# A change to a kernel

A Trainium2 kernel in raw Bass. Each change is traced through the code before it is run; then its result is given, and at the end why.

## The inputs

From the reference program:

~~~python
D_MODEL = 1024
BATCH = 1
SEQ = 256
DEPTH = 1
D_MIX = D_MODEL
LRU_WIDTH = D_MIX // 4
LRU_BLOCKS = 4
LRU_CONV = 4
LRU_C = 8.0
HG_HEADS = 4
HG_DK = 64
HG_DV = 64
HG_CHUNK = 64
ATT_HEADS = 8
ATT_HD = 64
MOBA_BLOCK = 256
MOBA_TOPK = 3
Q_BLOCK = 64
D_FF = 4 * D_MODEL
EPS = 1e-6
NEG = -1e30
TINY = 1e-30
SPLITS = (LRU_WIDTH, LRU_WIDTH,
          HG_HEADS * HG_DK, HG_HEADS * HG_DK, HG_HEADS * HG_DV, HG_HEADS * HG_DV,
          ATT_HEADS * ATT_HD, ATT_HEADS * ATT_HD, ATT_HEADS * ATT_HD)
D_IN = sum(SPLITS)
D_OUT_CAT = LRU_WIDTH + HG_HEADS * HG_DV + ATT_HEADS * ATT_HD
GLA_HEADS = 4
GLA_DK = 128
GLA_DV = 256
GLA_RANK = 16
GLA_TAU = 16.0
GLA_CHUNK = 64
GLA_QK = GLA_HEADS * GLA_DK
GLA_V = GLA_HEADS * GLA_DV
SGU_GROUPS = 8
SGU_CH = D_MODEL // SGU_GROUPS
SGU_W = SGU_GROUPS * SGU_CH
SGU_CHUNK = 128
PEER_HEADS = 8
PEER_NKEYS = 128
PEER_NEXP = PEER_NKEYS * PEER_NKEYS
PEER_DQ = 256
PEER_TOPK = 16
PEER_BLOCK = 128
IN_WIDTH = sum(IN_SIZES)
def setup_inputs(seed=0):
    out = dict(first_inputs(seed))
    for name, value in second_inputs(seed + 1).items():
        if name != "x":
            out[name + "_2"] = value
    return out
def setup_inputs(seed=0):
    import zlib
    import numpy as np
    out = dict(_drawn_inputs(seed))
    spreads = {}
    factors = {'lru_ba': 8.0,
     'lru_bx': 8.0,
     'hg_norm_w': 4.724,
     'lru_out_norm': 2.936,
     'b_ada_2': 4.011,
     'norm1_w_2': 8.0,
     'b_alpha_2': 8.0,
     'gla_norm_w_2': 8.0,
     'sgu_ln_w_2': 8.0,
     'sgu_ln_b_2': 8.0,
     'sgu_b_2': 8.0,
     'norm2_w_2': 8.0,
     'peer_w_q_2': 8.0,
     'peer_keys1_2': 8.0,
     'peer_keys2_2': 8.0,
     'peer_down_2': 8.0,
     'peer_up_2': 8.0,
     'final_norm_w_2': 2.818}
    for name, (base, spread) in spreads.items():
        noise = np.random.default_rng([zlib.crc32(name.encode()), seed]).standard_normal(out[name].shape)
        drawn = base * np.exp(spread * noise) if base else spread * noise
        out[name] = __import__('jax').numpy.asarray(drawn.astype(out[name].dtype))
    for name, factor in factors.items():
        out[name] = (out[name] * factor).astype(out[name].dtype)
    return out
~~~

## The kernel

This version passes the check below. Parts that the changes do not touch are left out, as marked.

~~~python
import concourse.bass as bass
from concourse import mybir
from concourse.alu_op_type import AluOpType as ALU
from contextlib import ExitStack
import numpy as np
F32 = mybir.dt.float32
F32R = mybir.dt.float32r
U32 = mybir.dt.uint32
BF16 = mybir.dt.bfloat16
ACT = mybir.ActivationFunctionType
AX = mybir.AxisListType
P = 128
D = 1024
T = 256
TT = T // P
KC = D // P
# ... lines 17 to 19 left out
R = 4
# ... lines 21 to 24 left out
T_WOUT = T_IN_QK + N_IN_F
T_FFN = T_WOUT + N_WOUT
T_IN2_F = T_FFN + 2 * N_FFN
T_IN2_M = T_IN2_F + N_IN2_F
T_WOUT2 = T_IN2_M + N_IN2_M
# ... lines 30 to 35 left out
ADA_FIRST = 40
ADA_IN_FFN = 9
GROUPS = ["mix_T", "in_M", "y_T", "wout", "mlp_T", "ffn", "in2_T", "m_sv", "m_su", "m_v", "m_r",
          "m_ga", "m_gb", "merged_T", "wout2", "wq_T", "peer"]
TRANSPOSES = ["mix_T", "y_T", "mlp_T", "in2_T", "merged_T", "wq_T"]
READ_OUT = {"in_M": "in_m", "wout": "x1_done", "ffn": "x2_done", "m_v": "v_out", "m_r": "r_out",
            "m_ga": "ga_out", "m_gb": "gb_out", "m_su": "su_out", "m_sv": "sv_out", "wout2": "x3_done"}
def acc_freed(group, bank):
    before = GROUPS[:GROUPS.index(group)]
    if not before or group == "peer":
# ... lines 46 to 50 left out
    last = before[-1]
    if last == "in2_T":
        return (("xg_out", 1), ("xg_out", 2), ("qk_out", 7), ("qk_out", 8))[bank]
# ... lines 54 to 64 left out
def acc_filled(group, bank):
    before = GROUPS[:GROUPS.index(group)]
    n = sum(4 if g in TRANSPOSES else 3 for g in before) + bank + 1
# ... lines 68 to 105 left out
    def sync(self):
        self.eng.wait_ge(self.sem, self.n)
def build(nc, x, stream, ada, cols, rows, lru_w, hgmask, causal, alibi, iota, walr, wup, sguw, keys, out):
    ctx = ExitStack()
    with ctx:
# ... lines 111 to 113 left out
        def S(name):
            if name not in sems:
                sems[name] = ctx.enter_context(nc.semaphore(name))
            return sems[name]
# ... lines 118 to 120 left out
        xhl = sb("xhl", [P, 2, KC, T], F32R)
        xh, xl = xhl[:, 0], xhl[:, 1]
        ua = sb("ua", [P, 2, T])
        uh = sb("uh", [P, 2, T], F32R)
        ul = sb("ul", [P, 2, T], F32R)
# ... lines 126 to 150 left out
        xg = take(2048, KC, T)
        tmp = take(1024)
        ones = take(128)
# ... lines 154 to 181 left out
        mv, mr, mga, mgb, msu, msv = (take(2048, TT, D) for _ in range(6))
        t1, t2, t3, tG = (take(1024, 4, T) for _ in range(4))
# ... lines 184 to 195 left out
        sgw = take(1024, 8, P)
        caus = take(128)
        wal = take(128, KC, 16)
        wupt = t1.rearrange("p a b -> p (a b)")[0:16, 0:512]
        alT = t1.rearrange("p a b -> p (a b)")[0:16, 512:768]
# ... lines 201 to 230 left out
        bank = [ctx.enter_context(nc.psum_tensor(f"bank{i}", [P, 512], F32)) for i in range(8)]
# ... lines 232 to 245 left out
        hi_done, lo_done, tile_used = S("hi_done"), S("lo_done"), S("tile_used")
# ... lines 247 to 250 left out
        def _(sp):
            def tile(slot, row, free):
                if free is not None:
                    sp.wait_ge(lo_done, free)
                sp.dma_start(raw[:, slot, :], stream[bass.ds(row, P), :]).then_inc(raw_full[slot], 16)
# ... lines 256 to 275 left out
            for n in range(R, T_FFN):
# ... lines 277 to 283 left out
            for n in range(T_FFN, T_FFN + 10):
                tile(n % R, n * P, n - R + 1)
                if n % 2 == 0:
                    ada_tile((n - T_FFN) // 2 + 2 * R + 2)
            first = T_FFN + 10
# ... lines 289 to 303 left out
            sp.dma_start(sgw.rearrange("p a b -> p (a b)"), sguw).then_inc(S("consts2_in"), 16)
# ... lines 305 to 351 left out
        def _(pool):
            def lo(slot, count):
                pool.wait_ge(hi_done, count)
                nc.gpsimd.tensor_tensor(wlo[:, slot, :], raw[:, slot, :], whi[:, slot, :].bitcast(F32),
                                        ALU.subtract).then_inc(lo_done, 1)
# ... lines 357 to 366 left out
            def root(sem, count, total, dst, scale):
                pool.wait_ge(sem, count)
# ... lines 369 to 373 left out
            nc.gpsimd.memset(ones, 1.0).then_inc(S("ones_set"), 1)
# ... lines 375 to 392 left out
            los(T_IN2_F + R - 1, T_IN2_M + 8 + R - 1)
            root(S("squares"), squared("sgv"), s_(SS["sgv"]), rs("sgv"), 1.0 / D)
            los(T_IN2_M + 8 + R - 1, T_IN2_M + 40 + R - 1)
            root(S("gla_ss"), 8, gss, grs, 1.0 / 256)
            los(T_IN2_M + 40 + R - 1, T_WQ + 1)
# ... lines 398 to 419 left out
        def _(act):
            def hi(slot, group, used):
                act.wait_ge(raw_full[slot], group * 16 + 16)
                if used is not None:
                    act.wait_ge(tile_used, used)
                nc.scalar.activation(whi[:, slot, :], raw[:, slot, :], ACT.Copy).then_inc(hi_done, 1)
# ... lines 426 to 437 left out
            def sums(src, tt, n, scratch, dst, done):
                nc.scalar.activation(scratch[:, tt, 0:n], src, ACT.Square, accum_out=dst[:, tt:tt + 1])\
# ... lines 440 to 492 left out
            nc.scalar.activation(bank[1][:, :].rearrange("p (a b) -> p a b", a=2), zF[:, 2:4, :], ACT.Square)\
# ... lines 494 to 524 left out
            nc.scalar.activation(bank[0][:, :].rearrange("p (a b) -> p a b", a=2), lb_, ACT.Square)\
# ... lines 526 to 574 left out
            act.wait_ge(tile_used, T_WOUT)
# ... lines 576 to 579 left out
            head_exp(6)
            head_exp(7)
            head_pT(6)
            upper_of(T_WOUT + 4, T_WOUT + 5)
            head_pT(7)
            upper_of(T_WOUT + 5, T_WOUT + 6)
            for tt in range(TT):
                act.wait_ge(S("att_y"), tt + 1)
                act.wait_ge(S("squares"), squared("lru"))
                sums(y[:, tt, 512:1024], tt, 512, xn, s_(SS["att"]), S("squares"))
            for b in (2, 3):
                y_upper(b)
            upper_of(T_WOUT + R + 2, T_FFN + 2)
            upper_among("mlp_T", c_("mlp"), (0, 1))
            act.wait_ge(S("x1_done"), 3)
            sums(xres[:, 0, :], 0, D, xn, s_(SS["mlp"]), S("squares"))
            upper_of(T_FFN + 2, T_FFN + 3)
            upper_among("mlp_T", c_("mlp"), (2, 3))
# ... lines 598 to 622 stand in the diff
            over_z = zF.rearrange("p a b -> p (a b)")
            for tt in range(TT):
                act.wait_ge(S("x2_done"), 2 * tt + 2)
                sums(xres[:, tt, :], tt, D, over_xg, s_(SS["fin"]), S("squares"))
                for b in (2 * tt, 2 * tt + 1):
                    act.wait_ge(S("x2_weighted"), b + 1)
                    nc.scalar.activation(over_z[:, b * 512:(b + 1) * 512], bank[b][:, :], ACT.Square,
                                         accum_out=in2_sq[:, b:b + 1]).then_inc(S("in2_sq"), 1)
            for tt in range(TT):
                act.wait_ge(S("in2_sq"), 2 * tt + 2)
                act.wait_ge(S("roots"), rooted(f"in2{tt}"))
                nc.scalar.activation(xn[:, tt, 512:1024], bank[2 * tt + 1][:, :], ACT.Copy, scale=rs("n1", tt))\
                    .then_inc(S("in2_right"), 1)
            act.wait_ge(S("gain_set"), 1)
            upper_shifted("in2_T", gain[:, 0:8], mod[:, 0:8], 0, IN2_BANKS)
            upper_of(T_IN2_F + R - 1, T_IN2_F + R)
            def read_out(group, tiles_end, dst, func, sum_to=None):
                for b in range(4):
                    if b < 3:
                        act.wait_ge(acc_ready, acc_filled(group, b))
                    else:
                        act.wait_ge(tile_used, tiles_end)
# ... lines 645 to 650 left out
            his(T_IN2_F + R + 3, T_IN2_M + 8 + 3)
            read_out("m_sv", T_IN2_M + 8, msv, ACT.Gelu, st[:, 2 * SS["sgs"]:2 * SS["sgs"] + 4])
            act.wait_ge(S("sg_mean"), 1)
            for tt in range(TT):
                nc.scalar.activation(xn[:, tt, :], msv[:, tt, :], ACT.Square, bias=s_(SS["sgm"])[:, tt:tt + 1],
                                     accum_out=s_(SS["sgv"])[:, tt:tt + 1]).then_inc(S("squares"), 1)
            his(T_IN2_M + 8 + 3, T_IN2_M + 16 + 3)
            read_out("m_su", T_IN2_M + 16, msu, ACT.Gelu)
            act.wait_ge(S("z_abs"), 1)
            own(nc.scalar.activation(t1, t1, ACT.Exp, scale=-1.0))
            own.sync()
            nc.scalar.activation(t1, t1, ACT.Ln, bias=1.0).then_inc(S("z_ln"), 1)
            his(T_IN2_M + 16 + 3, T_IN2_M + 24 + 3)
            act.wait_ge(S("g_diff"), 1)
            nc.scalar.activation(t2, t1, ACT.Exp, scale=1.0 / 16)
            nc.scalar.activation(t3, t1, ACT.Exp, scale=-1.0 / 16).then_inc(S("g_dec"), 1)
            act.wait_ge(S("g_diffx"), 1)
            nc.scalar.activation(t1[:, :, 0:P], t1[:, :, 0:P], ACT.Exp, scale=-1.0 / 16)
            nc.scalar.activation(t1[:, :, P:T], tG[:, :, P:T], ACT.Exp, scale=1.0 / 16).then_inc(S("g_dec"), 1)
            his(T_IN2_M + 24 + 3, T_IN2_M + 32 + 3)
            act.wait_ge(S("r_out"), 4)
            nc.scalar.activation(xn, mr, ACT.Sigmoid).then_inc(S("r_sig"), 1)
            his(T_IN2_M + 32 + 3, T_IN2_M + 40 + 3)
            read_out("m_ga", T_IN2_M + 40, mga, ACT.Sigmoid)
            act.wait_ge(S("r_gated"), 1)
            act.wait_ge(S("gla_o"), 1)
            for tt in range(TT):
                for h in range(4):
                    nc.scalar.activation(xn[:, tt, h * T:(h + 1) * T],
                                         bank[4 + 2 * tt + h // 2][:, (h % 2) * T:(h % 2 + 1) * T], ACT.Square,
                                         accum_out=gss[:, 4 * tt + h:4 * tt + h + 1]).then_inc(S("gla_ss"), 1)
            upper_of(T_IN2_M + 40 + 3, T_WOUT2 + 2)
# ... lines 683 to 686 left out
            act.wait_ge(tile_used, T_IN2_M + 48)
# ... lines 688 to 694 left out
            for b in (2, 3):
                act.wait_ge(S("x3_done"), b + 1)
                half = slice((b % 2) * 512, (b % 2 + 1) * 512)
                nc.scalar.activation(xn[:, 1, half], xres[:, 1, half], ACT.Square, accum_out=in2_sq[:, b:b + 1])\
# ... lines 699 to 708 left out
            def expert_units(c, i):
                k = i * R if i is not None else 0
                if c < HALF:
                    act.wait_ge(tile_used, k + (T_PEER + c + 1))
# ... lines 713 to 732 left out
            def expert_upper(c, i, ahead=True):
                k = i * R if i is not None else 0
                if not (c < R and i is None):
                    act.wait_ge(tile_used, k + (T_UP + c + 1 - R))
# ... lines 737 to 757 left out
            for b in range(4):
                act.wait_ge(S("x4_done"), b + 1)
                at = (b // 2, slice((b % 2) * 512, (b % 2 + 1) * 512))
                nc.scalar.activation(last_sq[:, at[0], at[1]], xres[:, at[0], at[1]], ACT.Square,
# ... lines 762 to 766 left out
                        .then_inc(S("out_first"), 1)
            act.wait_ge(S("fin_weighted"), 4)
            act.wait_ge(S("roots"), rooted("last1"))
            nc.scalar.activation(fin_o[:, 1, 512:1024], fin_t[:, 1, 512:1024], ACT.Copy, scale=rs("out", 1))\
                .then_inc(S("out_right"), 1)
        @block.tensor
        def _(pe):
            def f_tile(slot, count, dst, turned=None, ks=range(KC)):
                pe.wait_ge(lo_done, count)
                for k in ks:
                    if turned and k % 2 == 0:
                        pe.wait_ge(S("turned_lo"), turn(turned, 4, k // 2 + 1))
                    h_, l_ = whi[:, slot, k * P:(k + 1) * P], wlo[:, slot, k * P:(k + 1) * P]
                    nc.tensor.matmul(dst, h_, xh[:, k, :], start=(k == 0), stop=False)
                    nc.tensor.matmul(dst, h_, xl[:, k, :], start=False, stop=False)
                    last = nc.tensor.matmul(dst, l_, xh[:, k, :], start=False, stop=(k == KC - 1))
                if KC - 1 in ks:
                    last.then_inc(tile_used, 1)
# ... lines 785 to 796 stand in the diff
                    if k < KC - 1:
                        nc.tensor.matmul(dst, h_, xhl[:, :, k, :], start=(k == 0), stop=False)
                        nc.tensor.matmul(dst[:, 0:T], l_, xh[:, k, :], start=False, stop=False)
                    else:
                        nc.tensor.matmul(dst[:, 0:T], l_, xh[:, k, :], start=False, stop=False)
                        nc.tensor.matmul(dst, h_, xhl[:, :, k, :], start=False, stop=True).then_inc(tile_used, 1)
            def m_tile(slot, count, ah, al, group=None, start=False, final=False, banks=range(4),
                       used=True):
                pe.wait_ge(lo_done, count)
                start = start or group is not None
                for b in banks:
                    tt, half = b // 2, b % 2
                    cs = slice(half * 512, (half + 1) * 512)
                    ts = slice(tt * P, (tt + 1) * P)
                    if group is not None:
                        name, n = acc_freed(group, b)
                        pe.wait_ge(S(name), n)
                    nc.tensor.matmul(bank[b][:, :], ah[:, ts], whi[:, slot, cs], start=start, stop=False)
                    nc.tensor.matmul(bank[b][:, :], ah[:, ts], wlo[:, slot, cs], start=False, stop=False)
                    last = nc.tensor.matmul(bank[b][:, :], al[:, ts], whi[:, slot, cs], start=False, stop=final)
                    if used and b == banks[-1]:
                        last.then_inc(tile_used, 1)
                    elif final:
                        last.then_inc(acc_ready, 1)
            def m_group(a, group, turned=None, before=lambda k: None, within={}):
                for k in range(KC):
                    before(k)
                    if turned and k % 2 == 0:
                        pe.wait_ge(S("turned_lo"), turn(turned, 4, k // 2 + 1))
                    def part(**kw):
                        m_tile((a + k) % R, a + k + 1, xh[:, k, :], xl[:, k, :], group if k == 0 else None,
                               final=(k == KC - 1), **kw)
                    if k in within:
                        part(banks=(0, 1), used=False)
                        within[k]()
                        part(banks=(2, 3))
                    else:
                        part()
            def m_group_by_banks(a, group, late, turned=None, before=lambda k: None, within={}, ahead=lambda b, k: None,
                                 order=range(4)):
                def tile(k, **kw):
                    m_tile((a + k) % R, a + k + 1, xh[:, k, :], xl[:, k, :], final=(k == KC - 1), **kw)
                for k in range(KC - late):
                    before(k)
                    if turned and k % 2 == 0:
                        pe.wait_ge(S("turned_lo"), turn(turned, 4, k // 2 + 1))
                    kw = dict(group=group if k == 0 else None)
                    if k in within:
                        tile(k, banks=(0, 1), used=False, **kw)
# ... lines 846 to 849 left out
                for b in order:
                    for k in range(KC - late, KC):
                        if turned and b == 0 and k % 2 == 0:
                            pe.wait_ge(S("turned_lo"), turn(turned, 4, k // 2 + 1))
                        ahead(b, k)
                        tile(k, banks=(b,), used=b == 3)
# ... lines 856 to 883 left out
            def keep_warm(n, dst):
                for _ in range(n):
                    nc.tensor.matmul(dst, uh[:, 0, 0:P], uh[:, :, :].rearrange("p a t -> p (a t)"), start=True, stop=True)
            def warm_up(n):
                pe.wait_ge(S("ones_set"), 1)
                for _ in range(n):
                    nc.tensor.matmul(bank[5][:, 0:P], ones, ones, start=True, stop=True)
# ... lines 891 to 912 left out
            def level_scores(n):
# ... lines 914 to 930 left out
                for c in range(2):
                    for tt in range(TT):
                        dst, at = (2 * tt + c) * P, tt * P
                        for a in range(0, P, 2 * h):
                            ks = slice(at + a, at + a + h)
                            qs = ks if h == P else slice(at + a + h, at + a + 2 * h)
                            to = slice(dst, dst + P) if h == P else slice(dst + a + h, dst + a + 2 * h)
                            for odd, ps in enumerate(sides):
                                last = nc.tensor.matmul(bank[4 + odd][a:a + h, to], hk[ps, c, ks], hq[ps, c, qs],
# ... lines 940 to 949 left out
            for n in range(N_IN_F):
                if n >= 2:
                    pe.wait_ge(S("in_f"), n - 1)
                if n == 1:
                    f_tile(n, n + 1, bank[5][:, 0:T], ks=range(KC // 2))
                    mix_row()
                    f_tile(n, n + 1, bank[5][:, 0:T], ks=range(KC // 2, KC))
                else:
                    f_tile(n % R, n + 1, bank[4 + n % 2][:, 0:T], None if n else "mix")
                if n == 4:
                    lru_gates()
            m_group(T_IN_M, "in_M",
                    before=lambda k: level_scores(k - 1) if k else None, within={KC - 1: lambda: level_scores(7)})
# ... lines 963 to 1024 left out
            def qk_tile(n):
# ... lines 1026 to 1029 left out
                f_tile(n % R, T_IN_QK + n + 1, bank[4 + n % 2][:, 0:T])
# ... lines 1031 to 1063 left out
            a_scores(7)
            def late_heads(k):
                if k == 1:
                    a_values(5)
                    a_turn(6)
                    a_turn(7)
                if k == 2:
                    a_values(6)
                    a_values(7)
            def att_turn():
                y_turn(2)
                y_turn(3)
            def x1_turn_first(b, k):
                if (b, k) in ((1, KC - 2), (1, KC - 1)):
                    turn_of("mlp_T", xres, "x1_done", k - (KC - 2), (0, 1))
            m_group_by_banks(T_WOUT, "wout", 2, "y", before=late_heads, within={3: att_turn}, ahead=x1_turn_first,
                             order=X1_ORDER)
            def x1_turn(n):
                if n == 0:
                    for tt in range(TT):
                        turn_of("mlp_T", xres, "x1_done", tt, (2, 3))
                else:
                    pe.wait_ge(S("ones_set"), 1)
                    for g in range(2):
                        ada_columns(g)
            def pairs(base, count, group, name, name_of_turn):
                def m_of(slot, count_, u, ready, **kw):
                    pe.wait_ge(S(name + "_lo"), ready)
                    m_tile(slot, count_, uh[:, u, :], ul[:, u, :], **kw)
                first_two(base, name_of_turn, x1_turn)
                m_of((base + 2) % R, base + 3, 0, 1, group=group)
# ... lines 1095 to 1108 stand in the diff
                    if tt == 0:
                        name, n = acc_freed("in2_T", b)
                        pe.wait_ge(S(name), n)
                    for j in range(2):
                        k = 2 * b + j
                        last = nc.tensor.transpose(bank[IN2_BANKS[b]][:, j * T + tt * P:j * T + (tt + 1) * P],
                                                   xn[:, tt, k * P:(k + 1) * P], ident[:, :])
                    if tt:
                        last.then_inc(acc_ready, 1)
            ada_row(8)
            ada_columns(6)
            keep_warm(3, bank[3][:, :])
            for n in range(2):
                f_tile_wide((T_IN2_F + n) % R, T_IN2_F + n + 1, bank[2 + n][:, :], None if n else "in2")
            ada_columns(7)
            for n in range(2, N_IN2_F):
                pe.wait_ge(S("qk_out"), n - 1)
                f_tile_wide((T_IN2_F + n) % R, T_IN2_F + n + 1, bank[2 + n % 2][:, :])
                if n == 3:
                    pe.wait_ge(S("mod_done"), 2)
                    ada_row(9)
            pe.wait_ge(S("gate1_done"), 2)
            pe.wait_ge(S("xg_out"), 4)
            pe.wait_ge(S("consts2_in"), 96)
            for k in range(KC):
                last = nc.tensor.matmul(bank[6][0:16, 0:T], wal[:, k, :], xg[:, k, :], start=(k == 0),
                                        stop=(k == KC - 1))
            last.then_inc(S("alr"), 1)
            m_group(T_IN2_M, "m_sv")
            pe.wait_ge(S("alr_out"), 1)
            for h in range(4):
                last = nc.tensor.matmul(bank[6 + h // 2][:, (h % 2) * T:(h % 2 + 1) * T], wupt[:, h * P:(h + 1) * P],
                                        alT, start=True, stop=True)
# ... lines 1142 to 1159 stand in the diff
                for h in range(4):
                    last = nc.tensor.matmul(bank[4 + tt][:, h * P:(h + 1) * P], t3[:, h, tt * P:(tt + 1) * P],
                                            t2[:, h, tt * P:(tt + 1) * P], start=True, stop=True)
                last.then_inc(S("g_sc"), 1)
            for h in range(4):
                last = nc.tensor.matmul(bank[6][:, h * P:(h + 1) * P], t1[:, h, 0:P], t1[:, h, P:T],
                                        start=True, stop=True)
            last.then_inc(S("g_sc"), 1)
            m_group(T_IN2_M + 32, "m_ga")
            pe.wait_ge(S("g_at"), 3)
            for tt in range(TT):
                for h in range(4):
                    dst = bank[4 + 2 * tt + h // 2][:, (h % 2) * T:(h % 2 + 1) * T]
                    last = nc.tensor.matmul(dst, AT[:, 4 * tt + h, :], mv[:, tt, h * T:(h + 1) * T],
                                            start=True, stop=(tt == 0))
                    if tt:
                        last = nc.tensor.matmul(dst, AT[:, 8 + h, :], mv[:, 0, h * T:(h + 1) * T],
                                                start=False, stop=True)
            last.then_inc(S("gla_o"), 1)
            m_group_by_banks(T_IN2_M + 40, "m_gb", 2)
# ... lines 1180 to 1184 left out
            m_group_by_banks(T_WOUT2, "wout2", 2, "merged", before=go_turn_rest)
# ... lines 1186 to 1188 left out
            keep_warm(4, bank[5][:, :])
            transposes("wq_T", "wq", xn, tts=(1,))
            keep_warm(8, bank[5][:, :])
            for n in range(2):
                f_tile_wide((T_WQ + n) % R, T_WQ + n + 1, bank[4 + n][:, :], None if n else "wq")
            for n in range(2, R):
                pe.wait_ge(S("pq_out"), n - 1)
                f_tile_wide((T_WQ + n) % R, T_WQ + n + 1, bank[4 + n % 2][:, :])
            with pe.Fori(0, N_WQ // R - 1) as i:
                for u in range(R):
                    pe.wait_ge(S("pq_out"), i * R + (R + u - 1))
                    f_tile_wide(u, i * R + (T_WQ + R + u + 1), bank[4 + u % 2][:, :])
# ... lines 1201 to 1211 left out
            def expert_f(c, i):
# ... lines 1213 to 1215 left out
                f_tile(c % R, k + (T_PEER + c + 1), bank[4 + c % 2][:, 0:T])
            def weights8(j, i):
                pe.wait_ge(S("onehot"), (i * 12 if i is not None else 0) + (2 * j + 2))
                pe.wait_ge(S("weighted"), (i * 6 if i is not None else 0) + max(2, j + 1))
                for t_ in range(8):
                    slot = (2 * j + t_ // 4) % 3
                    for part in range(3):
                        last = nc.tensor.matmul(bank[6 + j % 2][:, t_ * HALF:(t_ + 1) * HALF], oneB[slot][:, t_ % 4, :],
                                                oneA[:, slot, part, t_ % 4, :], start=(part == 0), stop=(part == 2))
# ... lines 1225 to 1240 left out
            def expert_f_wide(c, i):
                k = i * 12 if i is not None else 0
                pe.wait_ge(S("expert_act"), k + (c - 1))
                f_tile_wide(c % R, k + (T_PEER + c + 1), bank[4 + c % 2][:, :])
# ... lines 1245 to 1270 left out
            for b in range(4):
                for c in range(N_PEER - R + 1, N_PEER):
                    expert_m(c, None, final=(c == N_PEER - 1), banks=(b,), used=b == 3)
        @block.vector
        def _(v):
            own = Steps(v, S("dve_steps"))
            tst, tsc, ttt, stt = nc.vector.tensor_tensor, nc.vector.tensor_scalar, nc.vector.tensor_tensor, \
# ... lines 1278 to 1281 left out
            def turned(name, gains, first=0, banks=range(4), at=range(8)):
                for b in banks:
                    v.wait_ge(S("turned_hi"), turn(name, 4, b + 1))
                    if gains is None:
                        last = ttt(xl[:, 2 * b:2 * b + 2, :], bank[at[first + b]][:, :].rearrange("p (a t) -> p a t", a=2),
                                   xh[:, 2 * b:2 * b + 2, :].bitcast(F32), ALU.subtract)
                    else:
                        for j in range(2):
                            k = 2 * b + j
                            last = stt(xl[:, k, :], bank[b][:, j * T:(j + 1) * T], gains[:, k:k + 1],
                                       xh[:, k, :].bitcast(F32), ALU.mult, ALU.subtract)
                    last.then_inc(S("turned_lo"), 1)
            def turned_shifted(group, name, gains, shifts, at):
# ... lines 1295 to 1301 left out
                turned(name, None, at=at)
            def turned_among(name, gains, banks):
                for b in banks:
                    v.wait_ge(S("turned_hi"), turn(name, 4, b + 1))
                    for j in range(2):
                        k = 2 * b + j
                        last = stt(xl[:, k, :], bank[T_BANKS[b]][:, j * T:(j + 1) * T], gains[:, k:k + 1],
                                   xh[:, k, :].bitcast(F32), ALU.mult, ALU.subtract)
                    last.then_inc(S("turned_lo"), 1)
            def ada_tile(n):
                g, m = n // 4, n % 4
                acc_ = bank[7 if n < R else 6 if n < ADA_FIRST else 4][:, :]
                w_ = (adar if n < ADA_FIRST else adar2)[:, n % R, :]
# ... lines 1315 to 1319 left out
                for j in range(2):
                    k = 2 * m + j
                    src = w_[:, j * 512:(j + 1) * 512]
                    if k == 0:
                        ins = tsc(acc_, src, sil[:, 0:1], None, ALU.mult)
                    else:
                        ins = stt(ada_sum(g) if k == KC - 1 else acc_, src, sil[:, k:k + 1], acc_, ALU.mult, ALU.add)
# ... lines 1327 to 1336 left out
            def filled(group, b, tiles_end):
                if b < 3:
                    v.wait_ge(acc_ready, acc_filled(group, b))
                else:
                    v.wait_ge(tile_used, tiles_end)
            v.wait_ge(S("col_in"), 16)
            turned("mix", c_("mix"))
            stt(tiny[:, 0:2], c_("lam"), -1.0, c_("lam"), ALU.mult, ALU.max).then_inc(S("lam_abs"), 1)
# ... lines 1345 to 1347 left out
            def in_f(n):
                v.wait_ge(tile_used, n + 1 if n < N_IN_F else T_IN_QK + n - N_IN_F + 1)
                k = F_ORDER[n]
                d_, src = zF[:, k, :], bank[4 + n % 2][:, 0:T]
                stt(d_, src, 0.125 if k in (8, 9, 10, 11) else 1.0, mix_r, ALU.mult, ALU.mult)\
                    .then_inc(S("in_f"), 1)
            def chunks(a, n, dst, done):
                with v.Fori(0, n // 2) as i:
                    for u in range(2):
                        v.wait_ge(tile_used, i * 2 + (a + u + 1))
                        d_ = dst[:, bass.ds(i * 2 + u, 1), :]
                        src = bank[4 + u][:, :].rearrange("p (a b t) -> p a t b", a=1, b=2)
                        nc.vector.tensor_reduce(d_, src, AX.X, ALU.add).then_inc(done, 1)
# ... lines 1361 to 1368 left out
            def conv_tap(j):
                for c in range(2):
                    to = bank[1][:, c * T + 3 - j:(c + 1) * T]
                    last = stt(to, zF[:, c, 0:T - 3 + j], c_("convw", 4 * c + j), to, ALU.mult, ALU.add)
# ... lines 1373 to 1418 left out
            own(stt(acc, acc, 2.0, m, ALU.mult, ALU.add)); own.sync()
# ... lines 1420 to 1444 left out
            def level_up(h):
                halves_ = lambda t_: t_.rearrange("p (a two h) -> p a two h", two=2, h=h)
                t2 = tot(h).rearrange("p (a two) -> p a two", two=2)
                k0, q1 = halves_(hkf)[:, :, 0, :], halves_(hqf)[:, :, 1, :]
                own(ttt(k0, t2[:, :, 1:2].to_broadcast([P, 256 // h, h]), k0, ALU.mult))
                ttt(q1, t2[:, :, 0:1].to_broadcast([P, 256 // h, h]), q1, ALU.mult).then_inc(S("h_qk"), 1)
# ... lines 1451 to 1477 left out
            stt(lc, two(bank[0]), 1.0, lc, ALU.add, ALU.mult).then_inc(S("lru_m2"), 1)
# ... lines 1479 to 1483 left out
            def a_soft(h):
# ... lines 1485 to 1487 left out
                stt(sc[:, h % 2, :], ali, -2.0 ** -(h + 1), bank[2 if h < 6 else h - 2][:, 0:384], ALU.mult, ALU.subtract)\
                    .then_inc(S("a_raw"), 1)
                v.wait_ge(S("a_raw"), h + 1)
                for tt, (a, b) in enumerate(((0, 128), (128, 384))):
                    last = nc.vector.tensor_reduce(nmx[:, 2 * h + tt:2 * h + tt + 1], sc[:, h % 2, a:b], AX.X, ALU.min)
                last.then_inc(S("a_max"), 1)
            def y_lower(b):
                v.wait_ge(S("turned_hi"), turn("y", 4, b + 1))
                for j in range(2):
                    k = 2 * b + j
                    last = stt(xl[:, k, :], bank[Y_BANKS[b]][:, j * T:(j + 1) * T], c_("ygain", k),
                               xh[:, k, :].bitcast(F32), ALU.mult, ALU.subtract)
# ... lines 1500 to 1516 left out
            nc.vector.tensor_reduce(hss, h2.rearrange("p a (h e) -> p (a h) e", h=4), AX.X, ALU.add)\
# ... lines 1518 to 1521 left out
            own(stt(sg, sg, 1.0, zM[:, :, 256:512], ALU.add, ALU.mult)); own.sync()
            own(stt(yg, yg, 0.5, sg, ALU.mult, ALU.mult)); own.sync()
# ... lines 1524 to 1557 left out
            y_lower(3)
            for n in range(6, ADA_IN_FFN):
                ada_tile(n)
            def x_half(b):
                return xres[:, b // 2, (b % 2) * 512:(b % 2 + 1) * 512]
            def x1_add(n):
                filled("wout", n, T_FFN)
                b = X1_ORDER[n]
                ttt(x_half(b), x_half(b), bank[b][:, :], ALU.add).then_inc(S("x1_done"), 1)
            x1_add(0)
            x1_add(1)
            turned_among("mlp", c_("mlp"), (0,))
            x1_add(2)
            turned_among("mlp", c_("mlp"), (1,))
            x1_add(3)
            turned_among("mlp", c_("mlp"), (2, 3))
            v.wait_ge(S("squares"), squared("mlp"))
            inv = st[:, 2 * (RS_AT + SS["mlp"]):2 * (RS_AT + SS["mlp"]) + 2]
# ... lines 1576 to 1586 stand in the diff
            v.wait_ge(S("ffn_lo"), N_FFN)
            for half in range(2):
                own(nc.vector.tensor_copy(bank[4 + half][:, :], tmp[:, half * 512:(half + 1) * 512]))
            own.sync()
            both, small = s_(SS["sgm"]), s_(SS["sgv"])
            def x2_add(tt):
                for b in (2 * tt, 2 * tt + 1):
                    filled("ffn", b, T_IN2_F)
                    stt(x_half(b), bank[b][:, :], rs("mlp", tt), x_half(b), ALU.mult, ALU.add).then_inc(S("x2_done"), 1)
            def x2_weigh(tt):
                v.wait_ge(S("x2_done"), 2 * tt + 2)
                for b in (2 * tt, 2 * tt + 1):
                    ttt(bank[b][:, :], x_half(b), bank[4 + b % 2][:, :], ALU.mult).then_inc(S("x2_weighted"), 1)
            def both_squares(tt):
                v.wait_ge(S("squares"), squared("fin", tt + 1))
                own(tsc(small[:, tt:tt + 1], s_(SS["fin"])[:, tt:tt + 1], EPS / D, EPS * EPS, ALU.mult, ALU.add))
                v.wait_ge(S("in2_sq"), 2 * tt + 2)
                own(ttt(both[:, tt:tt + 1], in2_sq[:, 2 * tt:2 * tt + 1], in2_sq[:, 2 * tt + 1:2 * tt + 2], ALU.add))
                own.sync()
                stt(rs("n1", tt), both[:, tt:tt + 1], 1.0 / D, small[:, tt:tt + 1], ALU.mult, ALU.add)\
# ... lines 1607 to 1620 left out
            stt(gain[:, 0:8], mod[:, 8:16], 1.0, c_("n1"), ALU.add, ALU.mult).then_inc(S("gain_set"), 1)
# ... lines 1622 to 1624 left out
            def fin_scale(tt):
                stt(xres[:, tt, :], xres[:, tt, :], rs("fin", tt), tmp, ALU.mult, ALU.mult).then_inc(S("fin_done"), 1)
            def in2_f(n):
                v.wait_ge(tile_used, T_IN2_F + n + 1)
                nc.vector.tensor_reduce(qk[:, n, :], bank[2 + n % 2][:, :].rearrange("p (a t) -> p t a", a=2), AX.X,
# ... lines 1630 to 1637 left out
            for b in range(4):
                nc.vector.tensor_copy(xg[:, 2 * b:2 * b + 2, :],
                                      bank[IN2_BANKS[b]][:, :].rearrange("p (a t) -> p a t", a=2))\
                    .then_inc(S("xg_out"), 1)
# ... lines 1642 to 1645 left out
            stt(gain[:, 8:16], mod[:, 24:32], 1.0, c_("n2"), ALU.add, ALU.mult).then_inc(S("gain_set"), 1)
# ... lines 1647 to 1652 left out
                    filled(group, b, tiles_end)
                    nc.vector.tensor_copy(dst[:, b // 2, (b % 2) * 512:(b % 2 + 1) * 512], bank[b][:, :])\
                        .then_inc(S(done), 1)
            v.wait_ge(S("z_mm"), 1)
            for h in range(4):
                own(tsc(t2[:, h, :], bank[6 + h // 2][:, (h % 2) * T:(h % 2 + 1) * T], c_("balpha", h), None, ALU.add))
            own.sync()
            stt(t1, t2, -1.0, t2, ALU.mult, ALU.max).then_inc(S("z_abs"), 1)
            v.wait_ge(S("sv_out"), 4)
            sums = st[:, 2 * SS["sgs"]:2 * SS["sgs"] + 4].rearrange("p (a b) -> p a b", a=2)
            own(ttt(s_(SS["sgm"]).unsqueeze(2), sums[:, :, 0:1], sums[:, :, 1:2], ALU.add)); own.sync()
            tsc(s_(SS["sgm"]), s_(SS["sgm"]), -1.0 / D, None, ALU.mult).then_inc(S("sg_mean"), 1)
            v.wait_ge(S("consts2_in"), 96)
            ttt(sgw, sgw, caus.unsqueeze(1).to_broadcast([P, 8, P]), ALU.mult).then_inc(S("sgw_masked"), 1)
            v.wait_ge(S("roots"), rooted("sgv"))
            v.wait_ge(S("sg_mean"), 1)
            for tt in range(TT):
                own(stt(msv[:, tt, :], msv[:, tt, :], s_(SS["sgm"])[:, tt:tt + 1], rw[:, 0, :], ALU.add, ALU.mult))
# ... lines 1671 to 1681 stand in the diff
            read_out("m_v", T_IN2_M + 24, mv, "v_out")
            v.wait_ge(S("g_dec"), 1)
            ttt(t1[:, :, 0:P], tG[:, :, 0:P], tG[:, :, P - 1:P].to_broadcast([P, 4, P]), ALU.subtract)\
                .then_inc(S("g_diffx"), 1)
            stt(t2, t2, 128 ** -0.5, qk[:, 0:4, :], ALU.mult, ALU.mult)
            ttt(t3, t3, qk[:, 4:8, :], ALU.mult).then_inc(S("g_qk"), 1)
            v.wait_ge(S("g_dec"), 2)
            ttt(t1[:, :, 0:P], t1[:, :, 0:P], qk[:, 4:8, 0:P], ALU.mult)
            stt(t1[:, :, P:T], t1[:, :, P:T], 128 ** -0.5, qk[:, 0:4, P:T], ALU.mult, ALU.mult).then_inc(S("g_qk"), 1)
            for tt in range(TT):
                for g in range(8):
                    if g % 4 == 0:
                        v.wait_ge(S("sgu_mm"), 2 * tt + g // 4 + 1)
                    cs = slice(g * P, (g + 1) * P)
                    last = stt(msu[:, tt, cs], bank[4 + 2 * tt + g // 4][:, (g % 4) * P:(g % 4 + 1) * P],
                               c_("sgb", g), msu[:, tt, cs], ALU.add, ALU.mult)
                    if g % 4 == 3:
                        last.then_inc(S("sgu_done"), 1)
            read_out("m_r", T_IN2_M + 32, mr, "r_out")
# ... lines 1701 to 1714 left out
            for tt in range(TT):
                for h in range(4):
                    n = 4 * tt + h
                    last = stt(go[:, tt, h * T:(h + 1) * T], bank[4 + 2 * tt + h // 2][:, (h % 2) * T:(h % 2 + 1) * T],
# ... lines 1719 to 1727 left out
            turned("merged", None, first=4, banks=(0, 1))
# ... lines 1729 to 1732 left out
            turned("merged", None, first=4, banks=(2, 3))
# ... lines 1734 to 1787 left out
            ttt(tg, tv, tv[:, :, 0:1].to_broadcast([P, 16, 16]), ALU.subtract).then_inc(S("top_shift"), 1)
# ... lines 1789 to 1792 left out
            for tt in range(TT):
                ls = slice(8 * tt, 8 * tt + 8)
                e4 = eqs.rearrange("p (l k) n -> p l k n", l=8)
                for l in range(0, 8, 2):
                    hits = [bank[j][:, 0:8 * NPAIR].rearrange("p (k n) -> p k n", n=NPAIR) for j in range(4)]
                    for j in range(4):
                        ks = slice(8 * (j % 2), 8 * (j % 2) + 8)
                        own(ttt(hits[j], tpf[:, 8 * tt + l + j // 2, ks].unsqueeze(2).to_broadcast([P, 8, NPAIR]),
                                pairs_iota.unsqueeze(1).to_broadcast([P, 8, NPAIR]), ALU.is_equal))
                    own.sync()
                    for j in range(4):
                        ks = slice(8 * (j % 2), 8 * (j % 2) + 8)
                        own(ttt(e4[:, l + j // 2, ks], hits[j],
                                cidx[:, 8 * tt + l + j // 2, :].unsqueeze(1).to_broadcast([P, 8, NPAIR]), ALU.mult))
                    own.sync()
                own(nc.vector.tensor_reduce(tid[:, ls, :].rearrange("p a b -> p (a b)"), eqs, AX.X, ALU.add))
# ... lines 1809 to 1815 left out
            own(nc.vector.tensor_reduce(tsm, tg, AX.X, ALU.add)); own.sync()
# ... lines 1817 to 1820 left out
            own(ttt(rest, bank[7][:, 0:T], picks[:, 2, :], ALU.subtract)); own.sync()
            own(nc.vector.tensor_copy(picks[:, 3, :], rest)); own.sync()
            own(ttt(picks[:, 4, :], rest, picks[:, 3, :], ALU.subtract)); own.sync()
# ... lines 1824 to 1830 left out
            def onehots(half, q, i):
# ... lines 1832 to 1835 left out
                ts, slot = tokens(4, q, i), g % 3
                if g:
                    v.wait_ge(S("onehot"), k)
                bc = lambda s_, n: picks[:, s_, ts].unsqueeze(2).to_broadcast([P, 4, n])
# ... lines 1840 to 1844 left out
                ttt(oneB[slot], bc(1, P), counts.to_broadcast([P, 4, P]), ALU.is_equal)
                v.wait_ge(S("same"), k + 1)
                ttt(oneA[:, slot], same.unsqueeze(1).to_broadcast([P, 3, 4, HALF]),
                    picks[:, 2:5, ts].unsqueeze(3).to_broadcast([P, 3, 4, HALF]), ALU.mult).then_inc(S("onehot"), 1)
# ... lines 1849 to 1854 left out
            def lower(c, i, per=R):
                k = 0 if i is None else i * per
                v.wait_ge(S("u_hi"), k + (c + 1))
                ttt(xl[:, c % R, :], bank[5][:, 0:T], xh[:, c % R, :].bitcast(F32), ALU.subtract)\
                    .then_inc(S("u_lo"), 1)
            def summed(c, i):
                k = 0 if i is None else i * 12
                v.wait_ge(tile_used, k + (T_PEER + HALF + c + 1))
# ... lines 1863 to 1865 left out
                nc.vector.tensor_reduce(bank[1 + c % 2][:, 0:T], both_, AX.X, ALU.add).then_inc(S("expert_sum"), 1)
# ... lines 1867 to 1918 left out
def f_tiles(w):
    n = w.shape[1] // P
    return w.reshape(KC, P, n, P).transpose(2, 1, 0, 3).reshape(n, P, D)
# ... lines 1922 to 1928 left out
def kernel(**inputs):
# ... lines 1930 to 1937 left out
    tiles += list(np.concatenate([w_in[:, 1024:1536], w_in[:, 2560:3072]], 1).reshape(KC, P, D))
    tiles += in_f[N_IN_F:]
    tiles += list(a["w_out"][0].reshape(KC, P, D))
    tiles += interleave(f_tiles(a["w_ff1"][0]), a["w_ff2"][0].reshape(N_FFN, P, D))
    tiles += list(f_tiles(np.concatenate([q2, k2], 1)))
    for w in (sv, su, v2, r2, ga, gb):
        tiles += list(w.reshape(KC, P, D))
    tiles += list(a["w_out_2"][0].reshape(KC, P, D))
    tiles += list(f_tiles(a["peer_w_q_2"][0]))
    down = a["peer_down_2"][0].reshape(N_PEER, P, KC, P).transpose(0, 3, 2, 1).reshape(N_PEER, P, D)
# ... lines 1948 to 1969 left out
    arrays = {
# ... lines 1971 to 1978 left out
        "walr": alr.reshape(KC, P, 16).transpose(1, 0, 2).reshape(P, P),
# ... lines 1980 to 1992 left out
~~~

## The check

Each version is built for the chip and then run in the instruction-level simulator with its race detector on. The run must end, and the outputs must be finite and agree with the reference within bounds. A version can fail by a data race, a semaphore race, a deadlock, NaN or inf, wrong values, a read of memory that it has not written, or a refusal by the build. The simulator fills memory that was never written with NaN and refuses most reads of bytes that still belong to an earlier tile. The race detector takes semaphore waits and drains, with what follows from them, as order. Queue order serves between TensorE's matmuls and transposes, except in the row-tile case below; on another engine it does not order a compute instruction's write after an earlier compute instruction's read, whatever the distance. It also counts as data races, when nothing orders them, two engines on one PSUM bank and 32-partition quadrant, reads included; two matmuls from different row tiles of one tiling mode into one bank and quadrant; and two Pool instructions in which different Q7 cores both read or both write the same 16 partitions, the cores being counted from each operand's start partition. A wait on an engine's compute instruction covers its earlier compute instructions. Most reads of SBUF or PSUM bytes last written under another tensor's name are refused, padding included.

## Change 1, to the kernel above

~~~diff
--- before.py
+++ after.py
@@ -598,25 +598,25 @@
             act.wait_ge(S("x1_done"), 4)
             sums(xres[:, 1, :], 1, D, xn, s_(SS["mlp"]), S("squares"))
             upper_of(T_FFN + 3, T_FFN + R)
-            def unit(slot, used, n):
-                act.wait_ge(tile_used, used)
-                u_, w_ = bank[4 + slot][:, 0:T], bank[4 + slot][:, T:2 * T]
+            def unit(slot, n):
+                act.wait_ge(S("ffn_sum"), n)
+                u_ = bank[7][:, T:2 * T]
                 nc.scalar.activation(u_, u_, ACT.Relu).then_inc(S("ffn_relu"), 1)
                 act.wait_ge(S("ffn_relu"), n)
                 nc.scalar.activation(uh[:, slot, :], u_, ACT.Square)
-                nc.scalar.activation(w_, u_, ACT.Square).then_inc(S("ffn_act"), 1)
+                nc.scalar.activation(u_, u_, ACT.Square).then_inc(S("ffn_act"), 1)
             def units(base, count):
                 def his_of(i, n0):
                     for n in (base + 3 + n0 * 2, base + 4 + n0 * 2):
                         hi(n % R, i + n // R if i is not None else n // R,
                            i * R + (n + 1 - R) if i is not None else n + 1 - R)
-                unit(0, base + 1, 1)
+                unit(0, 1)
                 hi((base + 4) % R, (base + 4) // R, base + 1)
-                unit(1, base + 2, 2)
+                unit(1, 2)
                 his_of(None, 1)
                 with act.Fori(0, (count - 2) // 2) as j:
                     for u in range(2):
-                        unit(u, j * 4 + (base + 4 + 2 * u), j * 2 + (3 + u))
+                        unit(u, j * 2 + (3 + u))
                         his_of(j, 2 + u)
             units(T_FFN, N_FFN)
             over_xg = xg.rearrange("p a b -> p (a b)").rearrange("p (a d) -> p a d", a=TT)
@@ -785,12 +785,12 @@
             def first_two(base, turned, between):
                 for ks in (range(KC // 2), range(KC // 2, KC)):
                     for n in (base, base + 1):
-                        f_tile(n % R, n + 1, bank[4 + n % 2][:, 0:T], turned, ks)
+                        f_tile_wide(n % R, n + 1, bank[4 + n % 2][:, :], turned, ks)
                         if ks[0] == 0:
                             between(n - base)
-            def f_tile_wide(slot, count, dst, turned=None):
+            def f_tile_wide(slot, count, dst, turned=None, ks=range(KC)):
                 pe.wait_ge(lo_done, count)
-                for k in range(KC):
+                for k in ks:
                     if turned and k % 2 == 0:
                         pe.wait_ge(S("turned_lo"), turn(turned, 4, k // 2 + 1))
                     h_, l_ = whi[:, slot, k * P:(k + 1) * P], wlo[:, slot, k * P:(k + 1) * P]
@@ -1095,14 +1095,14 @@
                 with pe.Fori(0, (count - 2) // 2) as j:
                     for u in range(2):
                         pe.wait_ge(S(name + "_lo"), j * 2 + (1 + u))
-                        f_tile((base + 3 + 2 * u) % R, j * 4 + (base + 4 + 2 * u), bank[4 + u][:, 0:T])
+                        f_tile_wide((base + 3 + 2 * u) % R, j * 4 + (base + 4 + 2 * u), bank[4 + u][:, :])
                         m_of((base + 4 + 2 * u) % R, j * 4 + (base + 5 + 2 * u), (1 + u) % 2, j * 2 + (2 + u))
                 n = base + 2 * count - 1
                 m_of(n % R, n + 1, (count - 1) % 2, count, final=True)
             pairs(T_FFN, N_FFN, "ffn", "ffn", "mlp")
             for g in range(2, 6):
                 ada_columns(g)
-                keep_warm(2, bank[6][:, :])
+                keep_warm(3, bank[6][:, :])
             for tt in range(TT):
                 for b in range(4):
                     pe.wait_ge(S("in2_right" if b >= 2 else "in2_left"), tt + 1)
@@ -1142,18 +1142,16 @@
             last.then_inc(S("z_mm"), 1)
             m_group(T_IN2_M + 8, "m_su")
             m_group(T_IN2_M + 16, "m_v")
-            def sgu_products(k):
-                if k != 1:
-                    return
-                pe.wait_ge(S("sgw_masked"), 1)
-                pe.wait_ge(S("sv_done"), 2)
-                for tt in range(TT):
-                    for g in range(8):
-                        last = nc.tensor.matmul(bank[4 + 2 * tt + g // 4][:, (g % 4) * P:(g % 4 + 1) * P], sgw[:, g, :],
-                                                msv[:, tt, g * P:(g + 1) * P], start=True, stop=True)
-                        if g % 4 == 3:
-                            last.then_inc(S("sgu_mm"), 1)
-            m_group(T_IN2_M + 24, "m_r", before=sgu_products)
+            pe.wait_ge(S("sgw_masked"), 1)
+            pe.wait_ge(S("sv_done"), 2)
+            pe.wait_ge(S("g_diff"), 1)
+            for tt in range(TT):
+                for g in range(8):
+                    last = nc.tensor.matmul(bank[4 + 2 * tt + g // 4][:, (g % 4) * P:(g % 4 + 1) * P], sgw[:, g, :],
+                                            msv[:, tt, g * P:(g + 1) * P], start=True, stop=True)
+                    if g % 4 == 3:
+                        last.then_inc(S("sgu_mm"), 1)
+            m_group(T_IN2_M + 24, "m_r")
             pe.wait_ge(S("sgu_done"), 4)
             pe.wait_ge(S("g_qk"), 2)
             for tt in range(TT):
@@ -1576,11 +1574,16 @@
             own(tsc(inv, s_(SS["mlp"]), 1.0 / D, EPS, ALU.mult, ALU.add)); own.sync()
             own(nc.vector.reciprocal(inv, inv)); own.sync()
             for i in range(N_FFN):
-                v.wait_ge(S("ffn_act"), i + 1)
+                v.wait_ge(tile_used, T_FFN + (2 * i if i else 1))
                 if i >= 2:
                     v.wait_ge(tile_used, T_FFN + 2 * i - 1)
-                ttt(ul[:, i % 2, :], bank[4 + i % 2][:, T:2 * T], uh[:, i % 2, :].bitcast(F32), ALU.subtract)\
-                    .then_inc(S("ffn_lo"), 1)
+                if i:
+                    v.wait_ge(S("ffn_lo"), i)
+                u_ = bank[7][:, T:2 * T]
+                nc.vector.tensor_reduce(u_, bank[4 + i % 2][:, :].rearrange("p (a t) -> p t a", a=2), AX.X, ALU.add)\
+                    .then_inc(S("ffn_sum"), 1)
+                v.wait_ge(S("ffn_act"), i + 1)
+                ttt(ul[:, i % 2, :], u_, uh[:, i % 2, :].bitcast(F32), ALU.subtract).then_inc(S("ffn_lo"), 1)
                 if i < ADA_FIRST - ADA_IN_FFN:
                     ada_tile(ADA_IN_FFN + i)
             v.wait_ge(S("consts1_in"), 64)
@@ -1671,11 +1674,14 @@
                 own.sync()
                 stt(msv[:, tt, :], msv[:, tt, :], rs("sgv", tt), rw[:, 1, :], ALU.mult, ALU.add).then_inc(S("sv_done"), 1)
             v.wait_ge(S("z_ln"), 1)
-            own(stt(t2, t2, 0.0, t1, ALU.min, ALU.subtract)); own.sync()
+            own(stt(t2, t2, 0.0, t1, ALU.min, ALU.subtract))
+            v.wait_ge(S("xg_out"), 4)
+            ones_row = bank[5][:, 0:P]
+            own(nc.vector.memset(ones_row, 1.0)); own.sync()
             for h in range(4):
                 for tt in range(TT):
                     ts = slice(tt * P, (tt + 1) * P)
-                    own(nc.vector.tensor_tensor_scan(tG[:, h, ts], ones, t2[:, h, ts], 0.0, ALU.mult, ALU.add))
+                    own(nc.vector.tensor_tensor_scan(tG[:, h, ts], ones_row, t2[:, h, ts], 0.0, ALU.mult, ALU.add))
             own.sync()
             v8 = lambda t_: t_.rearrange("p a (b c) -> p (a b) c", b=2)
             ttt(v8(t1), v8(tG), v8(tG)[:, :, 63:64].to_broadcast([P, 8, P]), ALU.subtract).then_inc(S("g_diff"), 1)
~~~

### Trace

1. Hunks in order.
 - ACT `unit`: waits on `ffn_sum` instead of `tile_used`; works on one place, `bank[7][:, T:2 * T]`, instead of two halves of `bank[4 + slot]`. Touches `uh`, `ffn_relu`, `ffn_act`.
 - ACT `units`: calls lose the `used` argument.
 - PE `first_two`: `f_tile_wide` into all of bank 4 or 5; `f_tile_wide` gains `ks`.
 - PE `pairs`: `f_tile_wide` into `bank[4 + u][:, :]`; `keep_warm` goes from 2 to 3 on bank 6.
 - PE SGU: the products move from inside group m_r to before it, with an added wait on `g_diff`.
 - DVE FFN loop: waits on `tile_used`, reduces bank 4/5 into bank 7, increments `ffn_sum`, then subtracts.
 - DVE scan: a row of ones is now memset in `bank[5][:, 0:P]`, after a wait on `xg_out` 4.

2. Does each reduce wait for the right tile? PE order is f0 (base), f1 (base+1), m0 (base+2), f2 (base+3), m1 (base+4), f3 (base+5). So f_i ends at count base+2i for i ≥ 1, and f0 at base+1. `T_FFN + (2 * i if i else 1)` gives 1, 2, 4, 6, and 62 for i=31 (D_FF/P = 32 units). In the loop, j=14, u=1 issues f31 at base+61, count base+62. The counts agree.

3. May f_{i+2} overwrite its bank too soon? PE waits `S(name + "_lo"), j * 2 + (1 + u)` first: `ffn_lo` 1 before f2 into bank 4. That increment comes on the subtract, after reduce 0 on the same engine, and a wait on an instruction covers earlier ones. Middle trip j=7, u=1: f17 waits for 16, which covers reduce 15 on bank 5. Ordered.

4. Is the wide product complete? At k=0 `nc.tensor.matmul(dst, h_, xhl[:, :, k, :], start=(k == 0)` starts all 512 columns; the correction adds on columns 0:T; k=7 issues the correction and then the wide product with `stop=True`. Split into ks 0..3 and 4..7, start and stop occur once each. The reduce over `"p (a t) -> p t a"` adds h·xl to h·xh + l·xh. It is fp32, with one PSUM input and a 4-byte output, which the Trainium skill's PSUM page allows. Where `turn_of` and `ada_columns` write between the halves is left out.

5. Is `uh` overwritten while m_{i-2} reads it? ACT waits on `ffn_sum` i+1, whose reduce waited for f_i; PE runs m_{i-2} before f_i (m0 before f2). The explicit `T_FFN + 2 * i - 1` wait also remains. No hazard here.

6. Bank 7's right half across units: reduce i writes what ACT and DVE touched for unit i-1. `if i: v.wait_ge(S("ffn_lo"), i)` waits for the subtract of i-1, which itself waited on `ffn_act` i, and that covers all of ACT's instructions of unit i-1. So the write by DVE is after every earlier read. `ada_tile(9..39)` accumulates in bank 6, not 7. PE's `ada_columns(0)` and `(1)` are issued before the second half of f0, so reduce 0's wait covers them.

7. Now the order inside one `unit` on ACT, first trip n=1, slot 0:
 - Relu reads and writes `u_`, increments `ffn_relu`;
 - `act.wait_ge(S("ffn_relu"), n)` orders the next reads after the Relu's write;
 - `nc.scalar.activation(uh[:, slot, :], u_, ACT.Square)` reads bank 7, columns 256..511, with no increment;
 - `nc.scalar.activation(u_, u_, ACT.Square)` writes the same columns 256..511, with no wait between the two.
 Before the change the second Square wrote `w_`, columns T:2T of bank 4+slot, while both Squares read `u_` at 0:T: two reads, no conflict. Is the write now ordered after the first Square's read by anything? Both are on ACT; the check says that queue order on an engine other than TensorE does not order a write after an earlier read, whatever the distance. The nearest wait, on `ffn_relu`, stands before the read. `ffn_act` comes only on the write itself. So nothing closes it: a write after a read on the same bytes, in all 32 units. The neighbouring DVE wait on `ffn_lo` guards just this sort of pair on its own queue, while ACT has none.

8. Could ScalarE's FIFO excuse it? The Trainium skill's PSUM page calls ScalarE's queue strict FIFO, which is about issue; the check states separately that only waits and drains, with what follows from them, count. The finding stands.

9. `keep_warm(3, bank[6][:, :])`: the final `m_of` waits for `ffn_lo` 32, after `ada_tile(39)` at i=30, so DVE has left bank 6. One matmul more changes nothing.

10. Ones row in bank 5: the memset waits for `xg_out` 4, so DVE's copies out of the in2 transposes are done; `own.sync()` puts the scans after the memset. A scan has one PSUM input, `ones_row`, and SBUF `t2`, `tG`. Columns 0:P are all written before reading. PE next writes bank 5 in the SGU products, after `pe.wait_ge(S("g_diff"), 1)`, which covers the scans. ACT's reads of the in2 banks sit in the partly unseen `upper_shifted`; its place before `read_out("m_sv"` on ACT and the `z_abs` to `z_ln` chain put them ahead of the memset.

11. Does the new `g_diff` wait deadlock? `g_diff` needs `z_ln` and `sv_done`. ACT issues the Ln after `read_out("m_su", ...)`, before the his of M+19 onward; PE has finished m_su by then. DVE reaches `g_diff` before `read_out("m_v"`. PE waits after m_v, and ACT's next wait for `g_diff` follows its his up to M+26. The chain advances.

12. FFN progress: ACT hi's tile base+4 after unit 0 and base+5, base+6 after unit 1; reduce 2 needs base+3, prepared by `upper_of(T_FFN + 3, T_FFN + R)`; reduce 3 needs base+5. No cycle. The other deletions leave every `sgu_mm` increment (four) in place.

13. Weighing: arithmetic, counts and cross-engine order hold in the printed lines. The one open fault is step 7, present on every schedule and met at the first FFN unit, before the later hunks run. Values would probably be right, yet the race detector should report the in-place Square on `bank[7]` against the preceding Square's read. The forecast is a data race.

Verdict before the run: it fails with a data race (chance of passing: 6 in 100).

### Result

The version passed the check.

## Why change 1 passed

A near version failed with a data race:

~~~text
PsumBankConflict: PSUM bank conflict (core 0): DVE WRITE(bank7) and the earlier PE WRITE(bank7) both use PSUM bank 7, partitions 0-31, and nothing orders them: the earlier instruction is PE instruction #842 and engine DVE is only synchronized with PE instructions through #834.
Prior Instruction I-3038 :  PE Matmult out=[dt.float32@bank7_set+7:[[512, 128], [1, 1]]] in=[dt.float32@st_set+46:[[64, 128], [1, 1]], dt.float32@arena_set+7168:[[32768, 128], [1, 128]]] start_tensor_calc=True stop_tensor_calc=True tile_size=(128, 128) tile_position=(0, 0)  update:S[ada_cols]++1
[cut]
~~~

From that version to this one:

~~~diff
--- before.py
+++ after.py
@@ -787,5 +787,6 @@
                     for n in (base, base + 1):
                         f_tile_wide(n % R, n + 1, bank[4 + n % 2][:, :], turned, ks)
-                        between(n - base + ks[0])
+                        if ks[0] == 0:
+                            between(n - base)
             def f_tile_wide(slot, count, dst, turned=None, ks=range(KC)):
                 pe.wait_ge(lo_done, count)
@@ -1082,5 +1083,5 @@
                     for tt in range(TT):
                         turn_of("mlp_T", xres, "x1_done", tt, (2, 3))
-                if n == KC // 2:
+                else:
                     pe.wait_ge(S("ones_set"), 1)
                     for g in range(2):
~~~

The easiest place to break is the first DVE write of bank 7 in the FFN loop, `nc.vector.tensor_reduce(u_, ...)` with `u_ = bank[7][:, T:2 * T]`. Before it DVE waits only for `tile_used` at `T_FFN + 1`, the end of the first wide tile, and that wait covers just the PE instructions up to there.

`ada_columns(0)` and `ada_columns(1)` write bank 7 too. `if ks[0] == 0: between(n - base)`, with the `else:` in `x1_turn`, issues them at n = base + 1 in the first half, before the first tile's second half, so the wait covers them.

In the near version `between(n - base + ks[0])` and `if n == KC // 2:` (4) issued them after that tile's last matmul. The message fits: the earlier PE instruction is #842, with `update:S[ada_cols]++1` and output in `bank7_set+7`, while DVE is synchronized only through #834. Disjoint columns do not help: the check and the Trainium skill's PSUM page both go by bank and quadrant.

Later reduces wait for `ffn_lo` i, behind `ffn_act` i, which covers ACT's use of bank 7 in the unit before. Within a unit, ACT waits for `ffn_sum` and DVE for `ffn_act`.

The trace in hindsight. Step 7 decided the forecast and was wrong about the outcome. It took `nc.scalar.activation(uh[:, slot, :], u_, ACT.Square)` followed by `nc.scalar.activation(u_, u_, ACT.Square)` for a reported race. No wait stands between them, as it said, and the check's printed sentence denies queue order for a write after an earlier read; yet the run reported nothing.

That sentence and the result do not agree here, and the printed text does not explain it. Likely, not run: the second Square itself reads the bytes that it overwrites, so the detector compares against that read. No printed line would have settled it. The pass also settles nothing about the chip; step 8's strict FIFO is queue order.

Step 6 closed the bank 7 risk correctly, naming the order that the near version lost. The recounts of steps 2, 3 and 9 (62, 16, `ada_tile(39)` at i = 30) hold. Step 9's "One matmul more" is short: `keep_warm(3, bank[6][:, :])` stands inside `for g in range(2, 6)`, so the change adds one matmul in each of four trips, four in all; its conclusion is unaffected.

To carry over. When a vector instruction starts to use a PSUM bank that TensorE also writes for another purpose, check that each such matmul either is issued no later than the one whose increment the vector engine waits for, or itself comes after a wait for the vector engine's work there, disjoint columns included.
